# A change to a kernel

A Trainium2 kernel in Tile. Each change is traced through the code before it is run; then its result is given, and at the end why.

## The inputs

From the reference program:

~~~python
D_MODEL = 1024
BATCH = 1
SEQ = 4096
DEPTH = 1
N_META = 16
LRU_WIDTH = 1024
LRU_HEADS = 8
LRU_BLOCK = LRU_WIDTH // LRU_HEADS
CONV_WIDTH = 4
LRU_C = 8.0
RET_HEADS = 8
RET_QK_DIM = 64
RET_V_DIM = 128
RET_QK_WIDTH = RET_HEADS * RET_QK_DIM
RET_WIDTH = RET_HEADS * RET_V_DIM
CHUNK = 128
ROPE_BASE = 10000.0
MIX_WIDTH = LRU_WIDTH + RET_WIDTH
SPLIT_SIZES = (LRU_WIDTH, LRU_WIDTH, RET_QK_WIDTH, RET_QK_WIDTH, RET_WIDTH, RET_WIDTH)
IN_WIDTH = sum(SPLIT_SIZES)
EPS = 1e-6
kernel_name = 'hymba_style_rglru_retention_hybrid'
_first_inputs = setup_inputs
_narrow_inputs = setup_inputs
~~~

The reference program's inputs, by name, type and shape:

~~~text
x: float32 [1, 4096, 1024]
meta_tokens: float32 [16, 1024]
norm_gain: float32 [1, 1024]
w_in: float32 [1, 1024, 5120]
conv_w: float32 [1, 4, 1024]
conv_b: float32 [1, 1024]
w_rg: float32 [1, 8, 128, 128]
b_rg: float32 [1, 1024]
w_ig: float32 [1, 8, 128, 128]
b_ig: float32 [1, 1024]
lru_lambda: float32 [1, 1024]
ret_norm_gain: float32 [1, 1024]
w_out: float32 [1, 2048, 1024]
final_norm_gain: float32 [1024]
~~~

## The kernel

This version passes the check below.

~~~python
import math
from contextlib import ExitStack
import numpy as np
import concourse.bass as bass
import concourse.tile as tile
from concourse import mybir
from concourse._compat import with_exitstack
F32 = mybir.dt.float32
F32R = mybir.dt.float32r
AF = mybir.ActivationFunctionType
ALU = mybir.AluOpType
PSUM = bass.MemoryType.PSUM
DRAM = bass.MemoryType.DRAM
P = 128
D = 1024
KT = D // P
SEQ = 4096
NM = 16
NT = SEQ // P
HEADS = 8
QK = 64
VD = 128
EPS = 1e-6
LW = 1024
TB = 512
NBIG = 28
@with_exitstack
def hybrid_kernel(ctx: ExitStack, tc: tile.TileContext, xa, x, meta, w_in, w_out,
                  w_rg, w_ig, vecs, fgain, trig, trigm, mask, dec, ident, out):
    nc = tc.nc
    store = nc.sync
    cpool = ctx.enter_context(tc.tile_pool(name="const", bufs=1))
    big = ctx.enter_context(tc.tile_pool(name="big", bufs=NBIG))
    raws = ctx.enter_context(tc.tile_pool(name="raws", bufs=6))
    dpool = ctx.enter_context(tc.tile_pool(name="dpool", bufs=1, space=DRAM))
    psp = ctx.enter_context(tc.tile_pool(name="psp", bufs=2, space=PSUM))
    acd = ctx.enter_context(ExitStack())
    mp = acd.enter_context(tc.tile_pool(name="mp", bufs=2))
    ydram = [dpool.tile([P, 16, P], F32, name=f"ydram{n}") for n in range(NT)]
    def const(shape, name, src=None, dtype=F32):
        t = cpool.tile(shape, dtype, name=name)
        if src is not None:
            nc.sync.dma_start(out=t, in_=src)
        return t
    vec = const([P, 10, 8], "vec", vecs)
    gain = vec[:, 0, :]
    pm_half = const([P, 8], "pm_half")
    nc.vector.memset(pm_half, -0.5)
    rstd = const([P, NT + 1], "rstd")
    ssum = const([P, NT + 1], "ssum")
    state = const([P, 2, VD], "state")
    es = const([P, NT, 2], "es")
    er = const([P, NT], "er")
    carry = const([P, 4], "carry")
    hist = const([P, 4, 3], "hist")
    hb = const([P, 2, 8], "hb")
    wsc = const([P, 16], "wsc")
    c4 = const([P, 8], "c4")
    cm2 = const([P, 8], "cm2")
    def rsqrt_mean(dst, src, np_, cols, scale):
        nc.gpsimd.tensor_scalar(dst, src, scale, EPS, op0=ALU.mult, op1=ALU.add)
        nc.gpsimd.tensor_tensor(dst, dst, pm_half[:np_, :cols], op=ALU.pow)
    def channel_constants():
        nc.vector.tensor_scalar(hb, vec[:, 2:4, :], 0.5, None, op0=ALU.mult)
        nc.vector.memset(wsc[:, 0:8], 0.5)
        nc.vector.tensor_scalar(wsc[:, 8:16], vec[:, 5, :], 0.5, None, op0=ALU.mult)
        lam = vec[:, 4, :]
        tmp = {}
        for nm in ("ee", "nabs", "z", "zp", "w", "w2", "acc", "ml", "sp"):
            tmp[nm] = const([P, 8], "lam_" + nm)
        ee, nabs, z, zp, w, w2, acc, ml, sp = tmp.values()
        nc.vector.memset(ee, math.e)
        nc.scalar.activation(nabs, lam, AF.Abs)
        nc.vector.tensor_scalar(nabs, nabs, -1.0, None, op0=ALU.mult)
        nc.gpsimd.tensor_tensor(z, ee, nabs, op=ALU.pow)
        nc.vector.tensor_scalar(zp, z, 2.0, None, op0=ALU.add)
        nc.vector.reciprocal(zp, zp)
        nc.vector.tensor_tensor(w, z, zp, op=ALU.mult)
        nc.vector.tensor_tensor(w2, w, w, op=ALU.mult)
        nc.vector.memset(acc, 1.0 / 19.0)
        for n in range(17, 0, -2):
            nc.vector.tensor_tensor(acc, acc, w2, op=ALU.mult)
            nc.vector.tensor_scalar(acc, acc, 1.0 / n, None, op0=ALU.add)
        nc.vector.tensor_tensor(acc, acc, w, op=ALU.mult)
        nc.vector.tensor_scalar(ml, lam, -1.0, 0.0, op0=ALU.mult, op1=ALU.max)
        nc.vector.scalar_tensor_tensor(sp, acc, 2.0, ml, op0=ALU.mult, op1=ALU.add)
        nc.vector.tensor_scalar(c4, sp, 2.0, None, op0=ALU.mult)
        nc.vector.tensor_scalar(cm2, sp, -4.0, None, op0=ALU.mult)
    def split(src, hi, lo, scale=None):
        if scale is None:
            nc.scalar.activation(hi, src, AF.Identity)
            return nc.vector.tensor_tensor(lo, src, hi.bitcast(F32), op=ALU.subtract)
        else:
            nc.scalar.activation(hi, src, AF.Identity, scale=scale)
            nc.vector.scalar_tensor_tensor(lo, src, scale, hi.bitcast(F32),
                                           op0=ALU.mult, op1=ALU.subtract)
    def mm3(ps, a, b, start, stop):
        (ah, al), (bh, bl) = a, b
        nc.tensor.matmul(ps, ah, bh, start=start, stop=False)
        nc.tensor.matmul(ps, ah, bl, start=False, stop=False)
        nc.tensor.matmul(ps, al, bh, start=False, stop=stop)
    w_lru = w_in.rearrange("(k p) c -> p k c", p=P)
    idf = None
    def lru_weight(ph, b, kind, fast):
        c0 = kind * LW + (4 * ph + b) * P
        raw = raws.tile([P, KT, P], F32, tag="raw", name="lraw")
        lloads.append(nc.sync.dma_start(out=raw, in_=w_lru[:, :, c0:c0 + P]))
        hi = big.tile([P, KT, P], F32R, tag="b", name="lwh")
        lo = big.tile([P, KT, P], F32R, tag="b", name="lwl")
        if fast:
            for k in range(KT):
                split(raw[:, k], hi[:, k], lo[:, k], scale=gain[:, k:k + 1])
        else:
            nc.gpsimd.tensor_tensor(raw, raw, gain.unsqueeze(2).to_broadcast([P, KT, P]), op=ALU.mult)
            split(raw, hi, lo)
        return hi, lo
    def gate_weight(ph):
        raw = raws.tile([P, 2, 4, P], F32, tag="raw", name="graw")
        nc.sync.dma_start(out=raw[:, 0], in_=w_rg[4 * ph:4 * ph + 4].rearrange("h i j -> i h j"))
        nc.sync.dma_start(out=raw[:, 1], in_=w_ig[4 * ph:4 * ph + 4].rearrange("h i j -> i h j"))
        hi = big.tile([P, 2, 4, P], F32R, tag="b", name="gwh")
        lo = big.tile([P, 2, 4, P], F32R, tag="b", name="gwl")
        split(raw, hi, lo)
        return hi, lo
    rws, rxs = {}, {}
    xloads = []
    lloads = []
    def ret_w(ph, kind, k2):
        if (ph, kind, k2) not in rws:
            raw = raws.tile([P, 2, 512], F32, tag="raw", name="cwraw")
            if kind == 0:
                for s in range(2):
                    c0 = 2048 + 512 * s + 256 * ph
                    nc.sync.dma_start(out=raw[:, :, s * 256:(s + 1) * 256],
                                      in_=w_lru[:, 2 * k2:2 * k2 + 2, c0:c0 + 256])
            else:
                c0 = 2048 + 1024 * kind + 512 * ph
                nc.sync.dma_start(out=raw, in_=w_lru[:, 2 * k2:2 * k2 + 2, c0:c0 + 512])
            hi = big.tile([P, 2, 512], F32R, tag="b", name="cwh")
            lo = big.tile([P, 2, 512], F32R, tag="b", name="cwl")
            for k in range(2):
                split(raw[:, k], hi[:, k], lo[:, k], scale=gain[:, 2 * k2 + k:2 * k2 + k + 1])
            rws[ph, kind, k2] = (hi, lo)
        return rws[ph, kind, k2]
    def ret_x(ph, n):
        if (ph, n) not in rxs:
            if n < 0:
                raw = raws.tile([P, KT, NM], F32, tag="raw", name="mraw")
                nc.sync.dma_start(out=raw, in_=xa[:, :, 0:NM])
                xm = big.tile([P, KT, P], F32R, tag="b", name="xm")
                nc.gpsimd.memset(xm.bitcast(F32), 0.0)
                split(raw, xm[:, :, 0:NM], xm[:, :, 32:32 + NM])
                rxs[ph, n] = xm
            else:
                i = next(j for j, tt in enumerate(ttiles) if n in tt[2])
                o = (n - ttiles[i][2][0]) * P + (NM if i == 0 else 0)
                parts = []
                for s, nm in enumerate(("xhi", "xlo")):
                    t = big.tile([P, KT, P], F32R, tag="b", name=nm)
                    nc.sync.dma_start(out=t.bitcast(F32), in_=xsd[i][s][:, :, o:o + P])
                    parts.append(t)
                rxs[ph, n] = tuple(parts)
        return rxs[ph, n]
    wst = [[[dpool.tile([P, 2, 512], F32, name=f"wst{h}_{i}_{g}") for g in range(2)] for i in range(8)]
           for h in range(2)]
    hdram = [dpool.tile([P, D], F32, name=f"hdram{n}") for n in range(NT)]
    def stage_w(h, k):
        r = []
        for kk in (k, k + 4):
            t = raws.tile([P, 2, 512], F32, tag="raw", name="sraw")
            r0 = (8 * h + kk) * P
            nc.sync.dma_start(out=t, in_=w_out[r0:r0 + P, :].rearrange("p (c d) -> p c d", c=2))
            nc.scalar.activation(t, t, AF.Identity, scale=wsc[:, 8 * h + kk:8 * h + kk + 1])
            r.append(t)
        (b11, b12), (b21, b22) = [(t[:, 0], t[:, 1]) for t in r]
        def put(i, src):
            store.dma_start(out=wst[h][i][k // 2][:, k % 2, :], in_=src)
        put(1, b11)
        put(2, b21)
        put(3, b22)
        nc.vector.tensor_tensor(b11, b12, b11, op=ALU.subtract)
        put(5, b11)
        nc.vector.tensor_tensor(b12, b22, b12, op=ALU.subtract)
        put(7, b12)
        nc.vector.tensor_tensor(b22, b22, b11, op=ALU.subtract)
        put(6, b22)
        nc.vector.tensor_tensor(b21, b21, b22, op=ALU.subtract)
        put(4, b21)
    wo = {}
    xwp = osp = gb = None
    chain = []
    def load(out_, in_):
        with ExitStack() as st:
            if chain:
                st.enter_context(tc.issue_after(chain.pop().ins))
            chain.append(nc.sync.dma_start(out=out_, in_=in_))
    ORDER = ((1, 0), (6, 1), (7, 2), (5, 3), (2, 0), (4, 2), (3, 3))
    def out_w(h, i, g):
        if (h, i, g) not in wo:
            raw = raws.tile([P, 2, 512], F32, tag="raw", name="oraw")
            load(raw, wst[h][i][g])
            pool = xwp if i in (3, 4) or (i, g) == (2, 1) else big
            hi = pool.tile([P, 2, 512], F32R, tag="b", name="owh")
            lo = pool.tile([P, 2, 512], F32R, tag="b", name="owl")
            split(raw, hi, lo)
            wo[h, i, g] = (hi, lo)
        return wo[h, i, g]
    class Unit:
        def __init__(self, h, n0, n1):
            self.h, self.n, self.y, self.raw = h, (n0, n1), {}, None
        def load(self):
            self.raw = []
            for n in self.n:
                t = raws.tile([P, 2, 4, P], F32, tag="raw", name="yraw")
                load(t, ydram[n][:, 8 * self.h:8 * self.h + 8, :].rearrange("p (g k) t -> p g k t", g=2))
                self.raw.append(t)
        def operand(self, i):
            if self.raw is None:
                self.load()
            (a11, a12), (a21, a22) = [(t[:, 0], t[:, 1]) for t in self.raw]
            if i == 6:
                if osp is None:
                    self.s1 = mp.tile([P, 4, P], F32, tag="mm", name="s1", bufs=4)
                else:
                    self.s1 = osp.tile([P, 4, P], F32, name="s1")
                nc.vector.tensor_tensor(self.s1, a21, a22, op=ALU.add)
                nc.vector.tensor_tensor(a21, a11, a21, op=ALU.subtract)
                nc.vector.tensor_tensor(a11, self.s1, a11, op=ALU.subtract)
            elif i == 3:
                nc.vector.tensor_tensor(a12, a12, a11, op=ALU.subtract)
            src = {1: a11, 6: a11, 7: a21, 5: getattr(self, "s1", None), 2: a12, 4: a22, 3: a12}[i]
            t = big.tile([P, 2, 4, P], F32R, tag="b", name="yop")
            self.y[i] = t
            return split(src, t[:, 0], t[:, 1])
    def residual(u):
        u.r = []
        for n in u.n:
            t = raws.tile([P, D], F32, tag="raw", name="xres")
            load(t, hdram[n])
            u.r.append(t)
    def late_unit(u):
        return u.h == 1 and u.n[1] == NT - 1
    def product(u, i, b):
        if i == 1:
            u.g = [psp.tile([P, 512], F32, tag=t, name=f"o{t}") for t in "abcd"]
        if i == 7:
            u.x = [osp.tile([P, D], F32, name=f"h{j}") for j in range(2)]
            if late_unit(u):
                residual(u)
        yt, ps = u.y[i], u.g[b]
        more = i in (2, 3, 4)
        for k in range(4):
            hi, lo = out_w(u.h, i, k // 2)
            ah, al = yt[:, 0, k, :], yt[:, 1, k, :]
            bh, bl = hi[:, k % 2], lo[:, k % 2]
            nc.tensor.matmul(ps, ah, bh, start=k == 0 and not more, stop=False, skip_group_check=more)
            nc.tensor.matmul(ps, ah, bl, start=False, stop=False, skip_group_check=more)
            mm = nc.tensor.matmul(ps, al, bh, start=False, stop=k == 3, skip_group_check=more)
        return mm
    def combine(u, i):
        g = u.g
        if i == 1:
            u.u = osp.tile([P, 512], F32, name="u2")
            nc.scalar.copy(out=u.u, in_=g[0])
            return
        if i == 6:
            return nc.vector.tensor_tensor(u.u, u.u, g[1], op=ALU.add)
        x0, x1 = u.x
        if i == 7:
            return nc.vector.tensor_tensor(x1[:, 512:], u.u, g[2], op=ALU.add)
        add = lambda o, p, q: nc.vector.tensor_tensor(o, p, q, op=ALU.add)
        if i == 5:
            return add(x1[:, 512:], x1[:, 512:], g[3])
        if late_unit(u):
            r0, r1 = u.r
            if i == 2:
                add(r0[:, 512:], r0[:, 512:], u.u)
                add(r1[:, :512], r1[:, :512], u.u)
                add(x1[:, 512:], r1[:, 512:], x1[:, 512:])
                return add(x0[:, :512], r0[:, :512], g[0])
            if i == 4:
                op = add(x1[:, :512], r1[:, :512], g[2])
                finished(u, 1, g[2])
            else:
                op = add(x0[:, 512:], r0[:, 512:], g[3])
                finished(u, 0, g[3])
            return op
        if i == 2:
            return nc.scalar.copy(out=x0[:, :512], in_=g[0])
        if i == 4:
            op = add(x1[:, :512], u.u, g[2])
            finished(u, 1, g[2])
        else:
            op = add(x0[:, 512:], u.u, g[3])
            finished(u, 0, g[3])
        return op
    ending = []
    def finished(u, j, sq):
        t, n = u.x[j], u.n[j]
        if u.h == 0:
            nc.gpsimd.dma_start(out=hdram[n], in_=t, accum_op=ALU.add)
            return
        if not late_unit(u):
            nc.gpsimd.dma_start(out=t, in_=hdram[n], accum_op=ALU.add)
        for c in range(2):
            nc.scalar.activation(sq, t[:, 512 * c:512 * c + 512], AF.Square, accum_out=es[:, n, c:c + 1])
        nc.gpsimd.tensor_scalar(er[:, n:n + 1], es[:, n, 0:1], es[:, n, 1:2], D * EPS,
                                op0=ALU.add, op1=ALU.add)
        nc.gpsimd.tensor_tensor(er[:, n:n + 1], er[:, n:n + 1], pm_half[:, 0:1], op=ALU.pow)
        ending.append((t, n))
    def end(keep=0):
        while len(ending) > keep:
            t, n = ending.pop(0)
            nc.vector.scalar_tensor_tensor(t, t, er[:, n:n + 1], gb, op0=ALU.mult, op1=ALU.mult)
            nc.gpsimd.dma_start(out=out[n * P:(n + 1) * P, :], in_=t)
    steps = []
    for h in range(2):
        for grp in [(0, 2)] + [(2 * v,) for v in range(2, 16)]:
            us = [Unit(h, n, n + 1) for n in grp]
            steps += [(u, i, b) for i, b in ORDER for u in us]
    def sweep():
        ready = 0
        for s, (u, i, b) in enumerate(steps):
            while ready < (8 if s < 4 else min(len(steps), max(10, s + 9))):
                v, j, _ = steps[ready]
                if j not in v.y:
                    sp = v.operand(j)
                ready += 1
            if s == 4:
                for j, _ in ORDER:
                    for g in range(2):
                        out_w(0, j, g)
            mm = product(u, i, b)
            if s == 3:
                yield mm, sp
                for v, j, _ in steps[:3]:
                    combine(v, j)
            if s >= 3:
                op = combine(u, i)
            if i == 4 or (i, u.n[0]) == (6, 4):
                with tc.issue_after(op.ins):
                    end(2 if i == 6 else 0)
            if u.h == 0 and u.n[1] == NT - 1:
                for g in range(2):
                    out_w(1, i, g)
        end()
    bounds = [0, NM + 2 * P] + [NM + 4 * P + TB * i for i in range(8)]
    ttiles = []
    for i in range(len(bounds) - 1):
        lo_, hi_ = bounds[i], bounds[i + 1]
        ttiles.append((lo_, hi_ - lo_, list(range(max(0, (lo_ - NM) // P), (hi_ - NM) // P))))
    xsd = [[dpool.tile([P, KT, tt[1]], F32, name=f"xs{i}_{s}") for s in range(2)]
           for i, tt in enumerate(ttiles)]
    rrow = [dpool.tile([1, TB], F32, name=f"rrow{i}") for i in range(len(ttiles))]
    with ExitStack() as ab:
        tp = ab.enter_context(tc.tile_pool(name="ab_t", bufs=1))
        def stats_tile(n):
            xn = raws.tile([P, D], F32, tag="raw", name="xn")
            if n < 0:
                nc.sync.dma_start(out=xn[:NM], in_=meta)
                nc.scalar.activation(xn[:NM], xn[:NM], AF.Square, accum_out=ssum[:NM, NT:NT + 1])
                rsqrt_mean(rstd[:NM, NT:NT + 1], ssum[:NM, NT:NT + 1], NM, 1, 1.0 / D)
                nc.gpsimd.tensor_copy(out=rstd[32:32 + NM, NT:NT + 1], in_=rstd[:NM, NT:NT + 1])
            else:
                nc.sync.dma_start(out=xn, in_=x[n * P:(n + 1) * P, :])
                nc.scalar.activation(xn, xn, AF.Square, accum_out=ssum[:, n:n + 1])
                rsqrt_mean(rstd[:, n:n + 1], ssum[:, n:n + 1], P, 1, 1.0 / D)
        def stats(i):
            t0, T, tiles = ttiles[i]
            if i == 0:
                stats_tile(-1)
            for n in tiles:
                stats_tile(n)
            if i > 0:
                store.dma_start(out=rrow[i][0, :T].rearrange("(n p) -> p n", p=P),
                                in_=rstd[:, tiles[0]:tiles[-1] + 1])
        def load_rb(ph, i):
            t0, T, tiles = ttiles[i]
            rb = mp.tile([P, TB], F32, tag="rb", name="rb", bufs=2)
            if ph == 0 and i == 0:
                pr = psp.tile([P, TB], F32, tag="c", name="pr")
                nc.tensor.matmul(pr[:, 0:NM], rstd[:NM, NT:NT + 1].to_broadcast([NM, P]), idf[:NM, :NM],
                                 start=True, stop=True)
                for j, n in enumerate(tiles):
                    nc.tensor.matmul(pr[:, NM + j * P:NM + (j + 1) * P],
                                     rstd[:, n:n + 1].to_broadcast([P, P]), idf, start=True, stop=True)
                nc.vector.tensor_copy(out=rb[:, :T], in_=pr[:, :T])
                store.dma_start(out=rrow[i][:, :T], in_=rb[0:1, :T])
            else:
                nc.sync.dma_start(out=rb[:, :T],
                                  in_=rrow[i][:, :T].partition_broadcast(P).rearrange("a b c -> a (b c)"))
            return rb
        def load_x(ph, i, k2):
            t0, T, tiles = ttiles[i]
            kk = slice(2 * k2, 2 * k2 + 2)
            if ph == 1 and i > 1:
                parts = []
                for s, nm in enumerate(("xhi", "xlo")):
                    t = big.tile([P, 2, TB], F32R, tag="b", name=nm)
                    nc.sync.dma_start(out=t[:, :, :T].bitcast(F32), in_=xsd[i][s][:, kk, :])
                    parts.append(t)
                return parts
            raw = raws.tile([P, 2, TB], F32, tag="raw", name="xraw")
            xloads.append(nc.sync.dma_start(out=raw[:, :, :T], in_=xa[:, 2 * k2:2 * k2 + 2, t0:t0 + T]))
            hi = big.tile([P, 2, TB], F32R, tag="b", name="xhi")
            lo = big.tile([P, 2, TB], F32R, tag="b", name="xlo")
            if ph == 0 and i == 0 and k2 >= 2:
                nc.scalar.activation(hi[:, :, :T], raw[:, :, :T], AF.Identity)
                nc.gpsimd.tensor_tensor(lo[:, :, :T], raw[:, :, :T], hi[:, :, :T].bitcast(F32), op=ALU.subtract)
            else:
                split(raw[:, :, :T], hi[:, :, :T], lo[:, :, :T])
            return hi, lo
        def keep_x(i, parts):
            with tc.issue_after(lloads[-1].ins):
                for k2, pair in enumerate(parts):
                    for s, t in enumerate(pair):
                        store.dma_start(out=xsd[i][s][:, 2 * k2:2 * k2 + 2, :], in_=t[:, :, :ttiles[i][1]].bitcast(F32))
        def proj(ps, wt, parts, T):
            whi, wlo = wt
            for k in range(KT):
                hi, lo = parts[k // 2]
                mm3(ps[:, :T], (whi[:, k, :], wlo[:, k, :]), (hi[:, k % 2, :T], lo[:, k % 2, :T]),
                    k == 0, k == KT - 1)
        def block_front(ph, i, b, px, rb, T):
            ch = 4 * ph + b
            xl = mp.tile([P, 3 + TB], F32, tag="xlb", name="xlb", bufs=2)
            if i == 0:
                nc.vector.memset(xl[:, 0:3], 0.0)
            else:
                nc.vector.tensor_copy(out=xl[:, 0:3], in_=hist[:, b, :])
            nc.vector.tensor_tensor(xl[:, 3:3 + T], px[:, :T], rb[:, :T], op=ALU.mult)
            nc.vector.tensor_copy(out=hist[:, b, :], in_=xl[:, T:T + 3])
            xc = mp.tile([P, TB], F32, tag="xc", name="xc", bufs=2)
            head = nc.scalar.activation(xc[:, :T], xl[:, 3:3 + T], AF.Identity,
                                 bias=vec[:, 1, ch:ch + 1], scale=vec[:, 9, ch:ch + 1])
            for j in range(3):
                conv = nc.vector.scalar_tensor_tensor(xc[:, :T], xl[:, j:j + T], vec[:, 6 + j, ch:ch + 1],
                                               xc[:, :T], op0=ALU.mult, op1=ALU.add)
            xch = mp.tile([P, TB], F32R, tag="xch", name="xch", bufs=2)
            xcl = mp.tile([P, TB], F32R, tag="xcl", name="xcl", bufs=2)
            split(xc[:, :T], xch[:, :T], xcl[:, :T])
            return xc, xch, xcl, conv, head
        def block_back(ph, gw, st, T):
            b, xc, xch, xcl, pg, rb = st
            ch = 4 * ph + b
            ps = []
            for g in range(2):
                pgt = psp.tile([P, TB], F32, tag="cd"[g], name="pgt")
                mm3(pgt[:, :T], (gw[0][:, g, b, :], gw[1][:, g, b, :]), (xch[:, :T], xcl[:, :T]), True, True)
                ps.append(pgt)
            sg = tp.tile([P, TB], F32, tag="sg", name="sg", bufs=5)
            tg = mp.tile([P, TB], F32, tag="tg", name="tg", bufs=1)
            nc.vector.tensor_tensor(sg[:, :T], pg[:, :T], rb[:, :T], op=ALU.mult)
            nc.scalar.activation(tg[:, :T], sg[:, :T], AF.Tanh, scale=0.5)
            nc.vector.scalar_tensor_tensor(sg[:, :T], tg[:, :T], 1.0, sg[:, :T], op0=ALU.add, op1=ALU.mult)
            a = tp.tile([P, TB], F32, tag="a", name="a", bufs=4)
            t = tp.tile([P, TB], F32, tag="t", name="t", bufs=4)
            m = tp.tile([P, TB], F32, tag="m", name="m", bufs=4)
            nc.scalar.activation(a[:, :T], ps[0][:, :T], AF.Tanh, bias=hb[:, 0, ch:ch + 1], scale=0.5)
            nc.scalar.activation(m[:, :T], ps[1][:, :T], AF.Tanh, bias=hb[:, 1, ch:ch + 1], scale=0.5)
            nc.scalar.activation(t[:, :T], a[:, :T], AF.Tanh, bias=c4[:, ch:ch + 1], scale=c4[:, ch:ch + 1])
            ex = nc.scalar.activation(a[:, :T], a[:, :T], AF.Exp, bias=cm2[:, ch:ch + 1], scale=cm2[:, ch:ch + 1])
            nc.vector.scalar_tensor_tensor(m[:, :T], m[:, :T], 1.0, xc[:, :T], op0=ALU.add, op1=ALU.mult)
            return b, a, t, m, sg, ex
        def tail_roots(backs, T):
            with tc.issue_after(backs[-1][-1].ins):
                for b, a, t, m, sg, ex in backs:
                    nc.scalar.activation(t[:, :T], t[:, :T], AF.Sqrt, scale=0.25)
        def tail(ph, i, back, T, tiles):
            b, a, t, m, sg, ex = back
            ch = 4 * ph + b
            nc.vector.scalar_tensor_tensor(t[:, :T], a[:, :T], 1.0, t[:, :T], op0=ALU.add, op1=ALU.mult)
            nc.vector.tensor_tensor(m[:, :T], m[:, :T], t[:, :T], op=ALU.mult)
            nc.vector.tensor_tensor_scan(t[:, :T], a[:, :T], m[:, :T],
                                         0.0 if i == 0 else carry[:, b:b + 1],
                                         op0=ALU.mult, op1=ALU.add)
            nc.vector.tensor_copy(out=carry[:, b:b + 1], in_=t[:, T - 1:T])
            nc.vector.tensor_tensor(sg[:, :T], sg[:, :T], t[:, :T], op=ALU.mult)
            o = NM if i == 0 else 0
            for j, n in enumerate(tiles):
                store.dma_start(out=ydram[n][:, ch, :], in_=sg[:, o + j * P:o + (j + 1) * P])
        lw, gws, xparts = {}, {}, {}
        def get_w(ph, b, kind, fast=False):
            if (ph, b, kind) not in lw:
                lw[ph, b, kind] = lru_weight(ph, b, kind, fast)
            return lw[ph, b, kind]
        def get_x(ph, i, k2):
            if (ph, i, k2) not in xparts:
                xparts[ph, i, k2] = load_x(ph, i, k2)
            return xparts[ph, i, k2]
        def get_g(ph):
            if ph not in gws:
                gws[ph] = gate_weight(ph)
            return gws[ph]
        last = len(ttiles) - 1
        prev = None
        backs, tails = [], []
        def finish(prev, conv=None):
            nonlocal backs, tails
            ph, gw, st, Tp, pi_, ptiles = prev
            backs.append(block_back(ph, gw, st, Tp))
            if len(backs) == 4:
                tail_roots(backs, Tp)
                tails = [(ph, pi_, bk, Tp, ptiles) for bk in backs]
                backs = []
            if tails and conv is not None:
                with tc.issue_after(conv.ins):
                    tail(*tails.pop(0))
        for ph in range(2):
            for i, (t0, T, tiles) in enumerate(ttiles):
                if ph == 0 and i == 0:
                    wz = big.tile([P, KT, P], F32R, tag="b", name="wz")
                    nc.vector.memset(wz[:, 0:4, :].bitcast(F32), 0.0)
                    pz = psp.tile([P, TB], F32, tag="c", name="pz")
                    for _ in range(12):
                        nc.tensor.matmul(pz, wz[:, 0, :], wz[:, 0:4, :], start=True, stop=True)
                    get_x(0, 0, 0)
                    get_w(0, 0, 0, True)
                parts = [get_x(ph, i, k2) for k2 in range(4)]
                if ph == 0 and i == 0:
                    get_w(0, 0, 1, True)
                    idf = const([P, P], "idf", ident)
                    get_w(0, 1, 0)
                    get_w(0, 1, 1)
                    stats(0)
                rb = None
                for b in range(4):
                    px = psp.tile([P, TB], F32, tag="a", name="px")
                    proj(px, get_w(ph, b, 0), parts, T)
                    pg = psp.tile([P, TB], F32, tag="b", name="pg")
                    proj(pg, get_w(ph, b, 1), parts, T)
                    if rb is None:
                        rb = load_rb(ph, i)
                        gw = get_g(ph)
                        if ph == 0 and i == 0:
                            channel_constants()
                    xc, xch, xcl, conv, head = block_front(ph, i, b, px, rb, T)
                    if prev is not None:
                        finish(prev, conv)
                    if b == (1 if i else 2) and ph == 0 and i < last:
                        with tc.issue_after(head.ins):
                            stats(i + 1)
                    if i == last:
                        if ph == 0:
                            if b == 0:
                                get_w(1, 0, 0)
                                get_w(1, 0, 1)
                            elif b == 1:
                                for k2 in range(3):
                                    get_x(1, 0, k2)
                            elif b == 2:
                                get_x(1, 0, 3)
                                get_g(1)
                        else:
                            if b == 0:
                                for k2 in range(3):
                                    ret_w(0, 0, k2)
                            elif b == 1:
                                ret_w(0, 0, 3)
                                ret_x(0, -1)
                            elif b == 2:
                                ret_x(0, 0)
                                ret_w(0, 1, 0)
                    prev = (ph, gw, (b, xc, xch, xcl, pg, rb), T, i, tiles)
                if (ph == 0) == (i > 1):
                    keep_x(i, parts)
            if ph == 0:
                get_w(1, 1, 0)
                get_w(1, 1, 1)
            else:
                for k2 in range(1, 4):
                    ret_w(0, 1, k2)
        finish(prev)
        while tails:
            tail(*tails.pop(0))
    with ExitStack() as cd:
        tp = cd.enter_context(tc.tile_pool(name="cd_t", bufs=2, reuse_waits="tile"))
        kp = cd.enter_context(tc.tile_pool(name="cd_c", bufs=2, reuse_waits="tile"))
        pads = []
        for nm in ("qbh", "qbl", "sbh", "sbl"):
            t = kp.tile([P, 2, 2, P], F32R, name=nm, bufs=1)
            nc.gpsimd.memset(t.bitcast(F32), 0.0)
            pads.append(t)
        qbh, qbl, sbh, sbl = pads
        def transpose4(dst, src):
            sv = src.rearrange("p (a g e) -> p a g e", a=4, g=4)
            for g in range(4):
                for q in range(4):
                    ins = nc.vector.transpose(dst[32 * g:32 * g + 32, :, 32 * q:32 * q + 32],
                                              sv[32 * q:32 * q + 32, :, g, :])
            return ins
        def state_parts():
            for j in range(2):
                r = slice(64 * j, 64 * j + 64)
                nc.scalar.copy(out=sbh[r, :, j, :], in_=state[r])
                nc.vector.tensor_tensor(sbl[r, :, j, :], state[r], sbh[r, :, j, :].bitcast(F32), op=ALU.subtract)
        late = []
        for ph in range(2):
            wts = {}
            def weights(kind):
                return [ret_w(ph, kind, k2) for k2 in range(4)]
            def proj(kind, xs):
                wt = weights(kind)
                ps = psp.tile([P, 512], F32, tag="abb"[kind], name=f"ps{kind}")
                xh, xl = xs
                for k in range(KT):
                    hi, lo = wt[k // 2]
                    mm3(ps, (xh[:, k, :], xl[:, k, :]), (hi[:, k % 2], lo[:, k % 2]), k == 0, k == KT - 1)
                return ps
            def proj_meta(kind, xm, c0):
                wt = weights(kind)
                ps = psp.tile([P, 512], F32, tag="ab"[kind], name=f"psm{kind}")
                for k in range(KT):
                    for s in range(2):
                        nc.tensor.matmul(ps[:, c0:], xm[:, k, :], wt[k // 2][s][:, k % 2, c0:],
                                         start=(k == 0 and s == 0), stop=(k == KT - 1 and s == 1))
                rm, rm32 = rstd[:NM, NT:NT + 1], rstd[32:32 + NM, NT:NT + 1]
                t = mp.tile([NM, 512], F32, tag="mm", name="mt", bufs=4)
                nc.scalar.activation(t[:, c0:], ps[32:32 + NM, c0:], AF.Identity, scale=rm32)
                r = mp.tile([NM, 512], F32, tag="mm", name="mr", bufs=4)
                nc.vector.scalar_tensor_tensor(r[:, c0:], ps[:NM, c0:], rm, t[:, c0:], op0=ALU.mult, op1=ALU.add)
                return r
            def rope(src, tg, rows, h0, h1, col, dcols):
                nh = h1 - h0
                pv = src[:rows, h0 * QK:h1 * QK].rearrange("p (h d) -> p h d", d=QK)
                m1 = mp.tile([P, 8, QK], F32, tag="tg", name="m1", bufs=1)
                m2 = mp.tile([P, 8, QK], F32, tag="xc", name="m2")
                rd = mp.tile([P, 8, QK], F32, tag="rb", name="rd")
                if col is None:
                    sc = dcols
                else:
                    sc = mp.tile([P, 8], F32, tag="sc", name="sc")
                    nc.gpsimd.tensor_scalar(sc, dcols, rstd[:, col:col + 1], None, op0=ALU.mult)
                nc.vector.tensor_tensor(m1[:rows, h0:h1], pv, tg[:rows, 0:64].unsqueeze(1).to_broadcast([rows, nh, QK]),
                                        op=ALU.mult)
                for s in range(2):
                    nc.vector.tensor_tensor(
                        m2[:rows, h0:h1, 32 * s:32 * s + 32], pv[:, :, 32 - 32 * s:64 - 32 * s],
                        tg[:rows, 64 + 32 * s:96 + 32 * s].unsqueeze(1).to_broadcast([rows, nh, 32]), op=ALU.mult)
                nc.vector.tensor_tensor(m1[:rows, h0:h1], m1[:rows, h0:h1], m2[:rows, h0:h1], op=ALU.add)
                nc.vector.tensor_tensor(rd[:rows, h0:h1], m1[:rows, h0:h1],
                                        sc.unsqueeze(2).to_broadcast([rows, nh, QK]), op=ALU.mult)
                return rd
            def front_qk(n):
                cur = {"n": n, "xs": ret_x(ph, n)}
                tg = mp.tile([P, 128], F32, tag="trig", name="tg")
                with tc.issue_after(xloads[-1].ins):
                    tl = nc.sync.dma_start(out=tg, in_=trig[n])
                with tc.issue_after(tl.ins):
                    if ph == 0:
                        store.dma_start(out=hdram[n], in_=x[n * P:(n + 1) * P, :])
                    elif n % 3 == 2 and n < 24:
                        stage_w(n // 12, n // 3 % 4)
                pqk = proj(0, cur["xs"])
                rd = rope(pqk, tg, P, 0, 8, n, dc[:, 0, :])
                kn = tp.tile([P, 2, 256], F32R, tag="kn", name="kn")
                split(rd[:, 4:8].rearrange("p h d -> p (h d)"), kn[:, 0], kn[:, 1])
                cur["rd"], cur["kn"] = rd, kn
                return cur
            def front_v(cur):
                n = cur["n"]
                pv_ = proj(1, cur["xs"])
                v = mp.tile([P, 512], F32, tag="xc", name="v")
                nc.scalar.activation(v, pv_, AF.Identity, scale=rstd[:, n:n + 1])
                cur["v"] = v
                if n < NT - 1:
                    vh = mp.tile([P, 512], F32R, tag="xch", name="vh")
                    vl = mp.tile([P, 512], F32R, tag="xcl", name="vl")
                    split(v, vh, vl)
                    cur["vs"] = (vh, vl)
            def front_g(cur):
                n = cur["n"]
                pg = proj(2, cur["xs"])
                gs = tp.tile([P, 512], F32, tag="gs", name="gs")
                th = tp.tile([P, 512], F32, tag="th", name="th", bufs=1)
                hr = tp.tile([P, 1], F32, tag="hr", name="hr")
                nc.gpsimd.tensor_scalar(hr, rstd[:, n:n + 1], 0.5, None, op0=ALU.mult)
                nc.scalar.activation(th, pg, AF.Tanh, scale=hr)
                nc.scalar.activation(gs, pg, AF.Identity, scale=rstd[:, n:n + 1])
                nc.vector.scalar_tensor_tensor(gs, th, 1.0, gs, op0=ALU.add, op1=ALU.mult)
                cur["gs"] = gs
                pT = tp.tile([P, 4, P], F32, tag="pT", name="pT", bufs=1)
                cur["tr"] = transpose4(pT, cur["rd"].rearrange("p h d -> p (h d)"))
                qh = tp.tile([P, 4, P], F32R, tag="qh", name="qh")
                ql = tp.tile([P, 4, P], F32R, tag="ql", name="ql")
                split(pT, qh, ql)
                for j in range(2):
                    r = slice(64 * j, 64 * j + 64)
                    nc.scalar.copy(out=qbh[r, :, j, :], in_=pT[r, 0:2, :])
                    nc.scalar.copy(out=qbl[r, :, j, :], in_=ql[r, 0:2, :].bitcast(F32))
                cur["q"] = (qh, ql)
            def back_s(st):
                qh, ql = st["q"]
                pS = psp.tile([P, 4, P], F32, tag="c", name="pS")
                for p2 in range(2):
                    mm3(pS[:, 2 * p2:2 * p2 + 2, :], (qh[:, 2 + p2, :], ql[:, 2 + p2, :]),
                        (qbh[:, p2], qbl[:, p2]), True, True)
                sm = tp.tile([P, 4, P], F32, tag="sm", name="sm")
                nc.vector.tensor_tensor(sm, pS, msk.rearrange("p (h c) -> p h c", c=P), op=ALU.mult)
                st["sm"] = sm
            def back_o(st):
                n, sm, v, kn = st["n"], st["sm"], st["v"], st["kn"]
                qh, ql = st["q"]
                po = psp.tile([P, 4, VD], F32, tag="d", name="po")
                for p2 in range(2):
                    mm3(po[:, 2 * p2:2 * p2 + 2, :], (qh[:, p2, :], ql[:, p2, :]), (sbh[:, p2], sbl[:, p2]),
                        True, False)
                    for j in range(2):
                        h = 2 * p2 + j
                        nc.tensor.matmul(po[:, h, :], sm[:, h, :], v[:, h * VD:(h + 1) * VD],
                                         start=False, stop=(j == 1))
                if n < NT - 1:
                    vh, vl = st["vs"]
                    pkv = psp.tile([P, 2, 2, VD], F32, tag="d", name="pkv")
                    for p2 in range(2):
                        c = slice(p2 * 128, p2 * 128 + 128)
                        c2 = slice(p2 * 256, p2 * 256 + 256)
                        mm3(pkv[:, p2], (kn[:, 0, c], kn[:, 1, c]), (vh[:, c2], vl[:, c2]), True, True)
                    for p2 in range(2):
                        for j in range(2):
                            r = slice(64 * j, 64 * j + 64)
                            nc.vector.scalar_tensor_tensor(state[r, p2, :], state[r, p2, :], dc[r, 2, p2:p2 + 1],
                                                           pkv[r, p2, j, :], op0=ALU.mult, op1=ALU.add)
                    state_parts()
                mv = tp.tile([P, 4, 2], F32, tag="mv", name="mv")
                bs = tp.tile([P, 4, 6], F32, tag="bs", name="bs")
                for h in range(4):
                    nc.vector.bn_stats(bs[:, h, :], po[:, h, :])
                    nc.vector.bn_aggr(mv[:, h, :], bs[:, h, :])
                rs = tp.tile([P, 4], F32, tag="rs", name="rs")
                rsqrt_mean(rs, mv[:, :, 1], P, 4, 1.0)
                nb = tp.tile([P, 4], F32, tag="nb", name="nb")
                nc.gpsimd.tensor_tensor(nb, mv[:, :, 0], rs, op=ALU.mult)
                nc.gpsimd.tensor_scalar(nb, nb, -1.0, None, op0=ALU.mult)
                on = mp.tile([P, 4, VD], F32, tag="xlb", name="on")
                for h in range(4):
                    nc.scalar.activation(on[:, h, :], po[:, h, :], AF.Identity, bias=nb[:, h:h + 1],
                                         scale=rs[:, h:h + 1])
                st["on"] = on
            def back_g(st):
                on = st["on"]
                nc.vector.tensor_tensor(on, on, st["gs"].rearrange("p (h d) -> p h d", d=VD), op=ALU.mult)
            def back_y(st, ph=ph):
                n, on = st["n"], st["on"]
                yt = mp.tile([P, 4, P], F32, tag="mm", name="yt", bufs=4)
                py = psp.tile([P, 4, P], F32, tag="c", name="py")
                for h in range(4):
                    nc.tensor.transpose(py[:, h, :], on[:, h, :], idf)
                nc.scalar.copy(out=yt, in_=py)
                store.dma_start(out=ydram[n][:, 8 + 4 * ph:12 + 4 * ph, :], in_=yt)
            msk = kp.tile([P, 4 * P], F32, tag="msk", name="msk", bufs=1)
            dc = mp.tile([P, 3, 8], F32, tag="dc", name="dc")
            tgm = mp.tile([P, 128], F32, tag="trig", name="tgm")
            weights(0)
            xm = ret_x(ph, -1)
            with tc.issue_after(xloads[-1].ins):
                nc.sync.dma_start(out=tgm[:NM], in_=trigm)
                nc.sync.dma_start(out=dc, in_=dec[ph])
                nc.sync.dma_start(out=msk, in_=mask[ph])
            mk = proj_meta(0, xm, 256)
            cur = front_qk(0)
            rdm = rope(mk, tgm, NM, 4, 8, None, dc[:NM, 1, 4:8])
            mv_ = proj_meta(1, xm, 0)
            vm = mv_
            front_v(cur)
            pkv = psp.tile([P, 2, 2, VD], F32, tag="d", name="pkvm")
            for h in range(4):
                p2, j = divmod(h, 2)
                nc.tensor.matmul(pkv[64 * j:64 * j + 64, p2, j, :], rdm[:NM, 4 + h, :], vm[:, h * VD:(h + 1) * VD],
                                 start=True, stop=True)
            for j in range(2):
                r = slice(64 * j, 64 * j + 64)
                nc.scalar.copy(out=state[r], in_=pkv[r, :, j, :])
            state_parts()
            front_g(cur)
            with tc.issue_after(cur["tr"].ins):
                for st, bg, by in late:
                    bg(st)
                    by(st)
            prev, prev2 = cur, None
            for n in range(1, NT + 1):
                cur = front_qk(n) if n < NT else None
                if n == NT - 1:
                    if ph == 0:
                        for k2 in range(4):
                            ret_w(1, 0, k2)
                    else:
                        for g in range(2):
                            out_w(0, 1, g)
                back_s(prev)
                if cur is not None:
                    front_v(cur)
                if n == NT - 1:
                    if ph == 0:
                        ret_x(1, -1)
                        for k2 in range(4):
                            ret_w(1, 1, k2)
                    else:
                        for g in range(2):
                            out_w(0, 6, g)
                if cur is not None:
                    front_g(cur)
                if n == NT - 1:
                    if ph == 0:
                        ret_x(1, 0)
                    else:
                        for g in range(2):
                            out_w(0, 7, g)
                back_o(prev)
                if ph == 0 and n == NT:
                    late = [(prev2, back_g, back_y), (prev, back_g, back_y)]
                elif prev2 is not None:
                    with tc.issue_after((cur or prev)["tr"].ins):
                        back_g(prev2)
                        back_y(prev2)
                prev, prev2 = cur, prev
            if ph == 1:
                sw = sweep()
                mark, sp = next(sw)
                with tc.issue_after(sp.ins):
                    back_g(prev2)
                with tc.issue_after(mark.ins):
                    back_y(prev2)
    acd.close()
    with ExitStack() as ee_:
        xwp = ee_.enter_context(tc.tile_pool(name="e_w", bufs=10, reuse_waits="tile"))
        osp = ee_.enter_context(tc.tile_pool(name="e_s", bufs=2, reuse_waits="tile"))
        gb = osp.tile([P, D], F32, name="gb", bufs=1)
        nc.sync.dma_start(out=gb, in_=fgain.partition_broadcast(P).rearrange("a b c -> a (b c)"))
        nc.vector.tensor_scalar(gb, gb, math.sqrt(D), None, op0=ALU.mult)
        for _ in sw:
            pass
def _tables():
    f = np.float32
    half = QK // 2
    inv = (10000.0 ** (-np.arange(half, dtype=np.float64) / half)).astype(f)
    ang = (np.arange(NM + SEQ, dtype=f)[:, None] * inv[None, :]).astype(f).astype(np.float64)
    cos, sin = np.cos(ang), np.sin(ang)
    tab = np.concatenate([cos, cos, -sin, sin], axis=1).astype(f)
    trigm = tab[:NM]
    trig = tab[NM:].reshape(NT, P, 128)
    lg = np.log1p(-np.exp2(-5.0 - np.arange(HEADS, dtype=np.float64)))
    idx = np.arange(P, dtype=np.float64)
    mask = np.zeros((2, P, 4, P))
    dec = np.zeros((2, P, 3, 8))
    for h in range(HEADS):
        ph, j = divmod(h, 4)
        ok = idx[None, :] >= idx[:, None]
        mask[ph, :, j, :] = np.where(ok, np.exp(-P * lg[h]), 0.0)
        dec[ph, :, 0, j] = np.exp((idx + 1.0) * lg[h])
        dec[ph, :, 0, 4 + j] = np.exp((P - 1.0 - idx) * lg[h]) * QK ** -0.5
        dec[ph, :NM, 1, 4 + j] = np.exp((NM - 1.0 - idx[:NM]) * lg[h]) * QK ** -0.5
    for ph in range(2):
        for p2 in range(2):
            for j in range(2):
                dec[ph, 64 * j:64 * j + 64, 2, p2] = np.exp(P * lg[4 * ph + 2 * p2 + j])
    return trig, trigm, mask.reshape(2, P, 4 * P).astype(f), dec.astype(f)
def kernel(**inputs):
    import concourse.bacc as _bacc
    from concourse.bass_utils import run_bass_kernel_spmd as _run
    i = {k: np.asarray(v) for k, v in inputs.items()}
    x = i["x"][0]
    col = lambda v: v.reshape(8, P).T
    trig, trigm, mask, dec = _tables()
    vecs = np.stack([col(i["norm_gain"][0]), col(i["conv_b"][0]), col(i["b_rg"][0]), col(i["b_ig"][0]),
                     col(i["lru_lambda"][0]), col(i["ret_norm_gain"][0])]
                    + [col(i["conv_w"][0, j]) for j in range(4)], axis=1)
    arrays = {
        "xa": np.concatenate([i["meta_tokens"], x]).reshape(NM + SEQ, KT, P).transpose(2, 1, 0),
        "x": x,
        "meta": i["meta_tokens"],
        "w_in": i["w_in"][0],
        "w_out": i["w_out"][0],
        "w_rg": i["w_rg"][0],
        "w_ig": i["w_ig"][0],
        "vecs": vecs,
        "fgain": i["final_norm_gain"].reshape(1, D),
        "trig": trig,
        "trigm": trigm,
        "mask": mask,
        "dec": dec,
        "ident": np.eye(P, dtype=np.float32),
    }
    nc = _bacc.Bacc("TRN2", target_bir_lowering=False, num_devices=1)
    feed, args = {}, []
    for name, a in arrays.items():
        a = np.ascontiguousarray(a)
        feed[f"in_{name}_dram"] = a
        args.append(nc.dram_tensor(f"in_{name}_dram", a.shape, mybir.dt.from_np(a.dtype),
                                   kind="ExternalInput").ap())
    args.append(nc.dram_tensor("out_0_dram", (SEQ, D), F32, kind="ExternalOutput").ap())
    with tile.TileContext(nc, schedule_with_timeline_sim=True) as tc:
        hybrid_kernel(tc, *args)
    r = _run(nc, [feed], core_ids=[0])
    return r.results[0]["out_0_dram"].reshape(1, SEQ, D)
~~~

## The check

Each version is built for the chip and then run in the instruction-level simulator with its race detector on. The run must end, and the outputs must be finite and agree with the reference within bounds. A version can fail by a data race, a semaphore race, a deadlock, NaN or inf, wrong values, a read of memory that it has not written, or a refusal by the build. The simulator fills memory that was never written with NaN and refuses most reads of bytes that still belong to an earlier tile. Tile gives a tile its slot at its first write; tiles of one tag take their slots in the order in which the code first writes them, while other ready work may be reordered; a deadlock over slots is found when the kernel is built. The race detector takes semaphore waits and drains, with what follows from them, as order. Queue order serves between TensorE's matmuls and transposes, except in the row-tile case below; on another engine it does not order a compute instruction's write after an earlier compute instruction's read, whatever the distance. It also counts as data races, when nothing orders them, two engines on one PSUM bank and 32-partition quadrant, reads included; two matmuls from different row tiles of one tiling mode into one bank and quadrant; and two Pool instructions in which different Q7 cores both read or both write the same 16 partitions, the cores being counted from each operand's start partition. A wait on an engine's compute instruction covers its earlier compute instructions. Most reads of SBUF or PSUM bytes last written under another tensor's name are refused, padding included.

## Change 1, to the kernel above

~~~diff
--- before.py
+++ after.py
@@ -86,9 +86,10 @@
         nc.vector.scalar_tensor_tensor(sp, acc, 2.0, ml, op0=ALU.mult, op1=ALU.add)
         nc.vector.tensor_scalar(c4, sp, 2.0, None, op0=ALU.mult)
         nc.vector.tensor_scalar(cm2, sp, -4.0, None, op0=ALU.mult)
+    hi_op = [None]
     def split(src, hi, lo, scale=None):
         if scale is None:
-            nc.scalar.activation(hi, src, AF.Identity)
+            hi_op[0] = nc.scalar.activation(hi, src, AF.Identity)
             return nc.vector.tensor_tensor(lo, src, hi.bitcast(F32), op=ALU.subtract)
         else:
             nc.scalar.activation(hi, src, AF.Identity, scale=scale)
@@ -207,7 +208,7 @@
         return wo[h, i, g]
     class Unit:
         def __init__(self, h, n0, n1):
-            self.h, self.n, self.y, self.raw = h, (n0, n1), {}, None
+            self.h, self.n, self.y, self.hi, self.raw = h, (n0, n1), {}, {}, None
         def load(self):
             self.raw = []
             for n in self.n:
@@ -231,7 +232,9 @@
             src = {1: a11, 6: a11, 7: a21, 5: getattr(self, "s1", None), 2: a12, 4: a22, 3: a12}[i]
             t = big.tile([P, 2, 4, P], F32R, tag="b", name="yop")
             self.y[i] = t
-            return split(src, t[:, 0], t[:, 1])
+            lo = split(src, t[:, 0], t[:, 1])
+            self.hi[i] = hi_op[0]
+            return lo
     def residual(u):
         u.r = []
         for n in u.n:
@@ -277,7 +280,10 @@
                 add(r0[:, 512:], r0[:, 512:], u.u)
                 add(r1[:, :512], r1[:, :512], u.u)
                 add(x1[:, 512:], r1[:, 512:], x1[:, 512:])
-                return add(x0[:, :512], r0[:, :512], g[0])
+                op = add(x0[:, :512], r0[:, :512], g[0])
+                square(u, 1, 1, g[0])
+                square(u, 0, 0, g[0])
+                return op
             if i == 4:
                 op = add(x1[:, :512], r1[:, :512], g[2])
                 finished(u, 1, g[2])
@@ -300,19 +306,37 @@
         if u.h == 0:
             nc.gpsimd.dma_start(out=hdram[n], in_=t, accum_op=ALU.add)
             return
-        if not late_unit(u):
+        if late_unit(u):
+            square(u, j, 1 - j, sq)
+            root(t, n)
+        else:
             nc.gpsimd.dma_start(out=t, in_=hdram[n], accum_op=ALU.add)
-        for c in range(2):
-            nc.scalar.activation(sq, t[:, 512 * c:512 * c + 512], AF.Square, accum_out=es[:, n, c:c + 1])
+            adding.append((u, j, sq))
+    adding = []
+    def square(u, j, c, sq):
+        n = u.n[j]
+        nc.scalar.activation(sq, u.x[j][:, 512 * c:512 * c + 512], AF.Square, accum_out=es[:, n, c:c + 1])
+    def root(t, n):
         nc.gpsimd.tensor_scalar(er[:, n:n + 1], es[:, n, 0:1], es[:, n, 1:2], D * EPS,
                                 op0=ALU.add, op1=ALU.add)
         nc.gpsimd.tensor_tensor(er[:, n:n + 1], er[:, n:n + 1], pm_half[:, 0:1], op=ALU.pow)
         ending.append((t, n))
-    def end(keep=0):
-        while len(ending) > keep:
+    def added(mark, keep=0):
+        while len(adding) > keep:
+            u, j, sq = adding.pop(0)
+            with tc.issue_after(mark.ins):
+                for c in range(2):
+                    square(u, j, c, sq)
+            root(u.x[j], u.n[j])
+    def end():
+        while ending:
             t, n = ending.pop(0)
-            nc.vector.scalar_tensor_tensor(t, t, er[:, n:n + 1], gb, op0=ALU.mult, op1=ALU.mult)
-            nc.gpsimd.dma_start(out=out[n * P:(n + 1) * P, :], in_=t)
+            parts = 2 if n >= NT - 2 else 1
+            for c in range(parts):
+                cols = slice(c * D // parts, (c + 1) * D // parts)
+                nc.vector.scalar_tensor_tensor(t[:, cols], t[:, cols], er[:, n:n + 1], gb[:, cols],
+                                               op0=ALU.mult, op1=ALU.mult)
+                (nc.gpsimd if parts == 1 else nc.sync).dma_start(out=out[n * P:(n + 1) * P, cols], in_=t[:, cols])
     steps = []
     for h in range(2):
         for grp in [(0, 2)] + [(2 * v,) for v in range(2, 16)]:
@@ -337,9 +361,11 @@
                     combine(v, j)
             if s >= 3:
                 op = combine(u, i)
-            if i == 4 or (i, u.n[0]) == (6, 4):
+            if i == 7 or (i, u.n[0]) == (1, 4):
+                added(u.hi[i], 2 if i == 1 else 0)
+            if i in ((6, 5) if u.n[0] == 4 else (4,)):
                 with tc.issue_after(op.ins):
-                    end(2 if i == 6 else 0)
+                    end()
             if u.h == 0 and u.n[1] == NT - 1:
                 for g in range(2):
                     out_w(1, i, g)
~~~

### Trace

1. Hunks in order.
 - `split` records its `AF.Identity` activation in `hi_op[0]` on the unscaled path.
 - `Unit` gains a dict `hi`, and `operand` fills `self.hi[i]` from `hi_op[0]`.
 - `combine`, late unit, i == 2: two `square` calls into PSUM tile `g[0]` (tag a), writing `es`.
 - `finished`: a late unit squares one half and calls `root`; other h == 1 units start the accumulate DMA and append to `adding`.
 - New `square`, `root` and `added` touch `es`, `er` and PSUM tiles of tags c and d.
 - `end` loses `keep`; rows of tiles 30 and 31 are scaled and stored in two column halves, issued from `nc.sync`.
 - `sweep`: `added` runs at i == 7 or at (1, n0 = 4); `end` runs at i == 4, or at 6 and 5 for n0 = 4.

2. Marks. Is `u.hi[i]` always set when `added(u.hi[i], ...)` evaluates it? The loop `while ready < (8 if s < 4 else min(len(steps), max(10, s + 9)))` builds operands beyond step s, and `if j not in v.y` calls `operand` once per unit and index. `self.hi[i] = hi_op[0]` follows the unscaled `split` directly, so it holds that unit's own ACT instruction. The first i == 7 is s = 4, where ready reaches 13. In h = 0 `adding` is empty, so the calls do nothing. `gb` is still None at the yield, but `ending` is empty then. Closed.

3. Name order. `adding`, `square`, `root` and `added` are defined in the kernel body before `next(sw)` runs the generator. `op` is read at i in (4, 5, 6) only after s >= 3, and `combine` returns an instruction for 4, 5 and 6. Only i == 1 returns None, and that value is not used by `end`. Closed.

4. Trips of h = 1, first group A = (0,1), B = (2,3). The steps end (A,4), (B,4), (A,3), (B,3). `finished` appends A1, B1, A0, B0. Then unit 4 runs.
 - (4,1): `added(u.hi[1], 2)` pops A1 and B1; squares go to A's and B's `g[2]`; `ending` holds their x1.
 - (4,6): `end()` scales and stores both x1.
 - (4,7): product, combine, then `added(..., 0)` pops A0 and B0, with squares into `g[3]`.
 - (4,5): `end()` stores both x0.
 - (4,2), (4,4), (4,3): unit 4's own j = 1 and j = 0 are appended at 4 and 3.

5. PSUM slots. Tags a to d have two banks each, eight banks in all. A and B hold both banks of every tag. Does unit 4's tag-c tile need a release that is traced later? Its first write is the product at (4,7), and A's late square into c was traced at (4,1). Its tag-d tile is first written at (4,5), and A0 and B0 squared into d at (4,7). Tags a and b of A were last read in A's own combines. No tile waits for an access that the code makes later.

6. A middle trip. Unit 6's c takes B's bank (B1 squared at (4,1)). Unit 4's entries are popped at (6,7), after unit 6's product wrote its own c. Unit 8's c, at (8,7), needs unit 4's bank, whose last access was traced at (6,7). The same holds for d at (8,5). The pattern repeats up to unit 28, popped at (30,7), with no successor to wait.

7. `osp` slots for `h0` and `h1`, two each. Unit 4 first writes x1 in combine(4,7); A's x1 was stored at (4,6). Unit 4 first writes x0 at (4,2), by `nc.scalar.copy`; A's x0 was stored at (4,5). Unit 6's x1 and x0 take B's, also stored. Unit 8's x1, at (8,7), needs unit 4's, which entered `ending` at (6,7) and left at (6,4). Unit 30 needs unit 26's, stored at (28,4). Every release precedes its successor's first write, so the delayed ending does not overrun two buffers. This was the place where dropping `keep` could have produced a slot deadlock; the 6 and 5 exceptions close it.

8. Cycles through `issue_after`. Squares on ACT get an edge to `u.hi[1]` or `u.hi[7]`, traced several steps earlier. `hi` depends on raw loads and a `big` slot with earlier-traced users. Every edge added points backwards in the code. The `end` edge covers the Vector scaling behind `op`, likewise earlier. No cycle.

9. Data order for the deferred squares. `nc.gpsimd.dma_start(out=t, in_=hdram[n], accum_op=ALU.add)` writes the whole x tile; `square` reads `u.x[j]` later, through the same tile, so the tracked dependency waits on the DMA. The square overwrites `g[2]` after combine's Vector read of that bank, a tracked pair on different engines in one bank. The Trainium skill's PSUM page makes two engines on one bank and quadrant a collision; here the scheduled dependency separates them, and the next unit's matmuls use the other bank of the tag.

10. Late unit, n = 30 and 31. At i == 2: x1[:, 512:] becomes `r1 + x1` after i = 5 already added `g[3]`; x0[:, :512] becomes `r0 + g[0]`. `square(u, 1, 1, g[0])` reads x1[:, 512:] into es[:, 31, 1]; `square(u, 0, 0, g[0])` reads x0[:, :512] into es[:, 30, 0]. Is `g[0]` still wanted? ORDER uses bank index 0 only at 1 and 2, and its final reader is the add just before. At i == 4, x1[:, :512] is written and `square(u, 1, 0, g[2])` fills es[:, 31, 0]. At i == 3, x0[:, 512:] is written and `square(u, 0, 1, g[3])` fills es[:, 30, 1]. With `1 - j`, j = 1 gives 0 and j = 0 gives 1: all four sums are written before their `root`.

11. `g[3]` at i == 3: the product reopens it with `more`, combine reads it, then the square overwrites it. No later matmul touches it. Both squares into `g[0]` are ACT writes of discarded values on one FIFO engine, with tracked accesses on one tile.

12. `root` uses the same two Pool instructions as before. Each runs from partition 0 over 128 partitions, so each Q7 core reads back only its own sixteen, and `er` columns are per n. No cross-core conflict.

13. `end` halves. For n >= 30, cols are 0:512 and 512:1024; `gb[:, cols]` matches the shape, `er[:, n:n+1]` is a legal scalar pointer, and both tensors start at partition 0. The halves write disjoint SBUF columns and disjoint columns of `out`. A plain fp32 store is allowed from `nc.sync`. At (30,4) `ending` holds unit 28's two tiles and x1 of tile 31; the `end()` after the loop takes tile 30. All 32 row blocks are written once.

14. Weighing. No arithmetic changes; when squares run and how the last rows leave do change. The riskiest new access is the deferred square into the previous unit's tag-c and tag-d banks; it is closed by `if i == 7 or (i, u.n[0]) == (1, 4): added(...)`, traced before the bank's next owner first writes. The x-tile slots are closed by the 6 and 5 endings. The forecast is that the version passes.

Verdict before the run: it passes the check (chance of passing: 88 in 100).

### Result

The version passed the check. It also gave the right result on a Trainium2 chip.

## Why change 1 passed

A near version deadlocked:

~~~text
DeadlockException: Deadlock detected!
Tile h1_23534 (needed by I-23547, InstTensorTensor from kernel.py::273) is waiting for a slot of tag 'h1' (without tag= or offset=, a tile's tag is its name) of pool 'e_s' (bufs=2); all of that tag's slots are held by h1_23303, h1_23322.
Tile h0_23533 (needed by I-23587, InstTensorCopy from kernel.py::295) is waiting for a slot of tag 'h0' (without tag= or offset=, a tile's tag is its name) of pool 'e_s' (bufs=2); all of that tag's slots are held by h0_23302, h0_23321.
Tile oa_23784 (needed by I-23788, InstMatmult from kernel.py::259) is waiting for a slot of tag 'a' of pool 'psp' (bufs=2); all of that tag's slots are held by oa_23488, oa_23642.
[cut]
~~~

From that version to this one:

~~~diff
--- before.py
+++ after.py
@@ -329,6 +329,6 @@
                     square(u, j, c, sq)
             root(u.x[j], u.n[j])
-    def end(keep=0):
-        while len(ending) > keep:
+    def end():
+        while ending:
             t, n = ending.pop(0)
             parts = 2 if n >= NT - 2 else 1
@@ -364,7 +364,7 @@
             if i == 7 or (i, u.n[0]) == (1, 4):
                 added(u.hi[i], 2 if i == 1 else 0)
-            if i == 4 or (i, u.n[0]) == (6, 4):
+            if i in ((6, 5) if u.n[0] == 4 else (4,)):
                 with tc.issue_after(op.ins):
-                    end(2 if i == 6 else 0)
+                    end()
             if u.h == 0 and u.n[1] == NT - 1:
                 for g in range(2):
~~~

The weak point is the `h0` and `h1` slots of pool `e_s`, two each. Units (0,1) and (2,3) hold both, and unit 4 needs an `h1` slot at i == 7 and an `h0` slot at i == 2. This change sends their four tiles through `adding`, so only the two x1 tiles are in `ending` when unit 4 reaches i == 6.

This version's `end()` at i == 6 stores both. The x0 tiles enter `ending` at i == 7 and are stored at i == 5, before `nc.scalar.copy(out=x0[:, :512], in_=g[0])`.

The near version called `end(2 if i == 6 else 0)`. With two entries, `while len(ending) > keep` stored nothing. The next `end` came at i == 4 under `tc.issue_after(op.ins)`, and that `op` writes unit 4's own x1, so it needs the slot that it should release. The message shows this: `h1_23534`, needed by an InstTensorTensor, and `h0_23533`, needed by an InstTensorCopy, each wait for a slot, with both slots of each tag held. The wait of `oa_23784` likely follows from these.

In the original kernel the call at i == 6 stored nothing either, but both x1 tiles had been stored at their own units' i == 4. Only the two x0 tiles were kept, until unit 4's i == 4, whose `op` writes x1 and needs no `h0` slot. The rule, from the code and the message, is that a slot's release must not depend on the write waiting for it.

The trace in hindsight. Steps 4 and 7 decided it: the entries popped at (4,1) and (4,7), the stores at (4,6) and (4,5), and unit 4's first writes of x1 and x0 after them all agree with the code.

Step 7 is false in "dropping `keep` could have produced a slot deadlock": draining more frees slots. Retaining `keep` = 2 was the danger, because `ending` then holds exactly two tiles at (4,6) and none is stored. Its closing line, the 6 and 5 exceptions, is right. Whether `end()` at 6 without the call at 5 would build is not run. Step 8's reason, that every added edge points backwards, is not enough alone: the near version's edges do so too, and the slot order of step 7 is what excludes the deadlock.

The pass settles the slot doubts of steps 5 to 8 at build time. The chip's right result is a separate observation.

To carry over. When a change puts a second queue in front of a deferred release, recount what the first queue holds at each drain: a `keep` count that was harmless with the old contents may hold back tiles whose slots are now needed. Check too that the next drain is not ordered behind an instruction that needs the same slot.
